# A change to a kernel

A Trainium2 kernel in raw Bass for eight cores. Each change is traced through the code before it is run; then its result is given, and at the end why.

## The reference

~~~python
import jax, jax.numpy as jnp
from jax import lax
import numpy as np
D_MODEL = 2048
BATCH = 8
SEQ = 2048
DEPTH = 4
CHUNK = 64
QBLK = 128
EPS = 1e-6
A_HEADS = 8
A_NOPE = 128
A_ROPE = 64
A_VDIM = 128
A_QLORA = 512
A_KVLORA = 256
ROPE_THETA = 10000.0
B_HEADS = 8
B_HDIM = 128
B_PREV = 8
B_BAND = (B_PREV + 1) * CHUNK
REL_CLIP = 128
SG_WIDTH = D_MODEL
SG_GROUPS = 8
SG_LEN = 128
A_WIDTH = A_HEADS * A_VDIM
B_WIDTH = B_HEADS * B_HDIM
AB_WIDTH = A_WIDTH + B_WIDTH
AB_IN = A_QLORA + A_KVLORA + A_ROPE + 3 * B_WIDTH + AB_WIDTH
N_EVEN = (DEPTH + 1) // 2
N_ODD = DEPTH // 2
kernel_name = "hybrid_mla_bandattn_gmlp_sandwich_adaln"
def rmsnorm(x, g):
    xf = x.astype(jnp.float32)
    y = xf * lax.rsqrt(jnp.mean(xf * xf, axis=-1, keepdims=True) + EPS)
    return y.astype(x.dtype) * g
def layernorm(x, g, b):
    xf = x.astype(jnp.float32)
    mu = jnp.mean(xf, axis=-1, keepdims=True)
    var = jnp.mean(jnp.square(xf - mu), axis=-1, keepdims=True)
    return ((xf - mu) * lax.rsqrt(var + EPS)).astype(x.dtype) * g + b
def rope(x, pos):
    half = x.shape[-1] // 2
    freqs = ROPE_THETA ** (-jnp.arange(half, dtype=jnp.float32) / half)
    ang = pos[:, None] * freqs[None, :]
    cos = jnp.cos(ang)[:, None, :].astype(x.dtype)
    sin = jnp.sin(ang)[:, None, :].astype(x.dtype)
    x1, x2 = x[..., :half], x[..., half:]
    return jnp.concatenate([x1 * cos - x2 * sin, x1 * sin + x2 * cos], axis=-1)
def chunk_causal_attention(q, k, v):
    bsz, s_len, h, dk = q.shape
    nb = s_len // QBLK
    scale = dk ** -0.5
    qb = q.reshape(bsz, nb, QBLK, h, dk).swapaxes(0, 1)
    kchunk = jnp.arange(s_len) // CHUNK
    def one(args):
        qi, i = args
        s = jnp.einsum('bqhd,bkhd->bhqk', qi, k, preferred_element_type=jnp.float32) * scale
        qchunk = (i * QBLK + jnp.arange(QBLK)) // CHUNK
        mask = kchunk[None, :] <= qchunk[:, None]
        p = jax.nn.softmax(jnp.where(mask, s, -jnp.inf), axis=-1)
        return jnp.einsum('bhqk,bkhd->bqhd', p.astype(v.dtype), v)
    o = lax.map(one, (qb, jnp.arange(nb)))
    return o.swapaxes(0, 1).reshape(bsz, s_len, h, v.shape[-1])
def chunk_band_attention(q, k, v, rel_table):
    bsz, s_len, h, d = q.shape
    nc = s_len // CHUNK
    scale = d ** -0.5
    pad = ((0, 0), (B_PREV * CHUNK, 0), (0, 0), (0, 0))
    kp = jnp.pad(k, pad)
    vp = jnp.pad(v, pad)
    rel = (B_PREV * CHUNK + jnp.arange(CHUNK))[:, None] - jnp.arange(B_BAND)[None, :]
    bias = rel_table[:, jnp.clip(rel, -REL_CLIP, REL_CLIP) + REL_CLIP].astype(jnp.float32)
    def one(i):
        qi = lax.dynamic_slice_in_dim(q, i * CHUNK, CHUNK, axis=1)
        kb = lax.dynamic_slice_in_dim(kp, i * CHUNK, B_BAND, axis=1)
        vb = lax.dynamic_slice_in_dim(vp, i * CHUNK, B_BAND, axis=1)
        s = jnp.einsum('bqhd,bkhd->bhqk', qi, kb, preferred_element_type=jnp.float32) * scale + bias[None]
        valid = (i - B_PREV) * CHUNK + jnp.arange(B_BAND) >= 0
        p = jax.nn.softmax(jnp.where(valid[None, None, None, :], s, -jnp.inf), axis=-1)
        return jnp.einsum('bhqk,bkhd->bqhd', p.astype(vb.dtype), vb)
    o = lax.map(one, jnp.arange(nc))
    return o.swapaxes(0, 1).reshape(bsz, s_len, h, d)
def mla_band_mixer(h, w_in, g_q, w_uq, g_kv, w_ukv, rel_table, w_out, pos):
    bsz, s_len, _ = h.shape
    z = h @ w_in
    o1 = A_QLORA
    o2 = o1 + A_KVLORA
    o3 = o2 + A_ROPE
    o4 = o3 + B_WIDTH
    o5 = o4 + B_WIDTH
    o6 = o5 + B_WIDTH
    cq, ckv, kr, bq, bk, bv, gate = jnp.split(z, [o1, o2, o3, o4, o5, o6], axis=-1)
    q = (rmsnorm(cq, g_q) @ w_uq).reshape(bsz, s_len, A_HEADS, A_NOPE + A_ROPE)
    q = jnp.concatenate([q[..., :A_NOPE], rope(q[..., A_NOPE:], pos)], axis=-1)
    kv = (rmsnorm(ckv, g_kv) @ w_ukv).reshape(bsz, s_len, A_HEADS, A_NOPE + A_VDIM)
    kr = rope(kr[:, :, None, :], pos)
    k = jnp.concatenate([kv[..., :A_NOPE], jnp.broadcast_to(kr, (bsz, s_len, A_HEADS, A_ROPE))], axis=-1)
    oa = chunk_causal_attention(q, k, kv[..., A_NOPE:]).reshape(bsz, s_len, A_WIDTH)
    shp = (bsz, s_len, B_HEADS, B_HDIM)
    ob = chunk_band_attention(bq.reshape(shp), bk.reshape(shp), bv.reshape(shp), rel_table)
    ob = ob.reshape(bsz, s_len, B_WIDTH)
    y = jnp.concatenate([oa, ob], axis=-1) * jax.nn.silu(gate)
    return y @ w_out
def spatial_gating_mixer(h, w_in, ln_g, ln_b, w_s, b_s, w_out):
    bsz, s_len, _ = h.shape
    u, v, gate = jnp.split(h @ w_in, 3, axis=-1)
    v = layernorm(v, ln_g, ln_b)
    n = s_len // SG_LEN
    dg = SG_WIDTH // SG_GROUPS
    v = v.reshape(bsz, n, SG_LEN, SG_GROUPS, dg)
    cpos = jnp.arange(SG_LEN) // CHUNK
    mask = cpos[None, :] <= cpos[:, None]
    ws = jnp.where(mask[None], w_s, jnp.zeros((), w_s.dtype))
    sv = jnp.einsum('gij,bnjgd->bnigd', ws, v) + b_s.T[:, :, None]
    y = u * sv.reshape(bsz, s_len, SG_WIDTH) * jax.nn.silu(gate)
    return y @ w_out
def setup_inputs(seed: int = 0) -> dict:
    key = jax.random.key(seed)
    ks = jax.random.split(key, 20)
    f32 = jnp.float32
    nrm = lambda k, shp, s: jax.random.normal(k, shp, f32) * s
    return {
        "x": nrm(ks[0], (BATCH, SEQ, D_MODEL), 1.0),
        "c": nrm(ks[1], (BATCH, D_MODEL), 1.0),
        "w_mod": nrm(ks[2], (DEPTH, D_MODEL, 3 * D_MODEL), 0.5 * D_MODEL ** -0.5),
        "b_mod": nrm(ks[3], (DEPTH, 3 * D_MODEL), 0.01),
        "g_pre": 1.0 + nrm(ks[4], (DEPTH, D_MODEL), 0.05),
        "g_post": 1.0 + nrm(ks[5], (DEPTH, D_MODEL), 0.05),
        "ab_w_in": nrm(ks[6], (N_EVEN, D_MODEL, AB_IN), D_MODEL ** -0.5),
        "a_g_q": 1.0 + nrm(ks[7], (N_EVEN, A_QLORA), 0.05),
        "a_w_uq": nrm(ks[8], (N_EVEN, A_QLORA, A_HEADS * (A_NOPE + A_ROPE)), A_QLORA ** -0.5),
        "a_g_kv": 1.0 + nrm(ks[9], (N_EVEN, A_KVLORA), 0.05),
        "a_w_ukv": nrm(ks[10], (N_EVEN, A_KVLORA, A_HEADS * (A_NOPE + A_VDIM)), A_KVLORA ** -0.5),
        "b_rel_bias": nrm(ks[11], (N_EVEN, B_HEADS, 2 * REL_CLIP + 1), 0.5),
        "ab_w_out": nrm(ks[12], (N_EVEN, AB_WIDTH, D_MODEL), AB_WIDTH ** -0.5),
        "sg_w_in": nrm(ks[13], (N_ODD, D_MODEL, 3 * SG_WIDTH), D_MODEL ** -0.5),
        "sg_ln_g": 1.0 + nrm(ks[14], (N_ODD, SG_WIDTH), 0.05),
        "sg_ln_b": nrm(ks[15], (N_ODD, SG_WIDTH), 0.01),
        "sg_w_s": nrm(ks[16], (N_ODD, SG_GROUPS, SG_LEN, SG_LEN), 0.5 * SG_LEN ** -0.5),
        "sg_b_s": 1.0 + nrm(ks[17], (N_ODD, SG_GROUPS, SG_LEN), 0.05),
        "sg_w_out": nrm(ks[18], (N_ODD, SG_WIDTH, D_MODEL), SG_WIDTH ** -0.5),
    }
def reference(x, c, w_mod, b_mod, g_pre, g_post, ab_w_in, a_g_q, a_w_uq, a_g_kv, a_w_ukv,
              b_rel_bias, ab_w_out, sg_w_in, sg_ln_g, sg_ln_b, sg_w_s, sg_b_s, sg_w_out):
    pos = jnp.arange(x.shape[1], dtype=jnp.float32)
    cs = jax.nn.silu(c)
    for l in range(DEPTH):
        mod = cs @ w_mod[l] + b_mod[l]
        shift, scale, gate = jnp.split(mod[:, None, :], 3, axis=-1)
        h = rmsnorm(x, g_pre[l]) * (1 + scale) + shift
        i = l // 2
        if l % 2 == 0:
            y = mla_band_mixer(h, ab_w_in[i], a_g_q[i], a_w_uq[i], a_g_kv[i], a_w_ukv[i],
                               b_rel_bias[i], ab_w_out[i], pos)
        else:
            y = spatial_gating_mixer(h, sg_w_in[i], sg_ln_g[i], sg_ln_b[i], sg_w_s[i],
                                     sg_b_s[i], sg_w_out[i])
        x = x + gate * rmsnorm(y, g_post[l])
    return x
~~~

## The kernel

This version passes the check below. Parts that the changes do not touch are left out, as marked.

~~~python
import numpy as np
from contextlib import ExitStack
import concourse.bass as bass
import concourse.mybir as mybir
from concourse.bass_utils import run_bass_kernel_spmd
F32 = mybir.dt.float32
BF16 = mybir.dt.bfloat16
AF = mybir.ActivationFunctionType
ALU = mybir.AluOpType
S = 2048
D = 2048
DEPTH = 4
# ... lines 13 to 34 left out
class Prog:
# ... lines 36 to 74 left out
    def op(self, eng, fn, r=(), w=(), wp=(), sig=True, dma=False):
# ... lines 76 to 81 left out
        if eng != "pe":
            xs = [t for t in (*r, *w, *wp) if t.psum]
# ... lines 84 to 96 left out
        else:
            xs = ()
# ... lines 99 to 162 left out
    def emit(self, eng, e):
        seen = {}
        for waits, fn, inc in self.stream[eng]:
            for k, v in waits.items():
                if seen.get(k, 0) >= v:
                    continue
# ... lines 169 to 174 left out
def build(depth=DEPTH):
    Tok.ALL = []
    nc = bass.Bass("TRN2", target_bir_lowering=False)
    def din(name, shape, dt=F32):
        return nc.dram_tensor(name, list(shape), dt, kind="ExternalInput").ap()
    def dscr(name, shape, dt):
        return nc.dram_tensor(name, list(shape), dt).ap()
    x_in = din("x", [S, D])
    ccol = din("ccol", [128, 16])
    w_mod = din("w_mod", [4, D, 6144])
    b_mod = din("b_mod", [4, 6144])
    g_pre = din("g_pre", [4, D])
    g_post = din("g_post", [4, D])
    ab_w_in = din("ab_w_in", [2, D, 5952])
# ... lines 189 to 204 left out
    XS = [dscr("XA", [S, D], F32), dscr("XB", [S, D], F32)]
    MODROW = dscr("MODROW", [4, 3, D], F32)
    VR = dscr("VR", [S, D], F32)
    es = ExitStack()
    with es:
        def sb(name, shape, dt):
            return es.enter_context(nc.sbuf_tensor(name, list(shape), dt))
        RG = [sb("RG0", [128, 32800], BF16), sb("RG1", [128, 32800], BF16)]
        G = [RG[r][:, 0:32768].rearrange("p (k t) -> p k t", t=2048) for r in range(2)]
        W = sb("W", [128, 16384], BF16)
        R = sb("R", [128, 11 * 2048 + 32], BF16)
        PS = es.enter_context(nc.psum_tensor("PS", [128, 4096], F32))
# ... lines 217 to 221 left out
        ccol_t = sb("ccol_t", [128, 16], F32)
        P = Prog(nc, es)
        GT = [[[Tok("G%d_%d_%d" % (r, k, t)) for t in range(16)] for k in range(16)] for r in range(2)]
# ... lines 225 to 228 left out
        PS_t = [Tok("PS%d" % i, psum=True) for i in range(8)]
        c_t = Tok("consts")
# ... lines 231 to 233 left out
        X_t = {id(XS[0]): [Tok("XA%d" % i) for i in range(16)], id(XS[1]): [Tok("XB%d" % i) for i in range(16)],
               id(out): [Tok("out%d" % i) for i in range(16)], id(x_in): [Tok("xin%d" % i) for i in range(16)]}
        MR_t = [[Tok("MR%d_%d" % (l, k)) for k in range(3)] for l in range(4)]
        VR_t = [Tok("VR%d" % i) for i in range(16)]
        def gt(r, ks, ts_):
            return [GT[r][k][t] for k in ks for t in ts_]
        T16 = range(16)
        def Rb(a, n):
            x = 32 if a >= 24 else 0
            assert a >= 24 or a + n <= 24
            return R[:, a * 512 + x:(a + n) * 512 + x]
        def Rf(a, n):
            return Rb(a, n).bitcast(F32)
        def RT(a, n):
            ks = []
            for k in range(a, a + n):
                if 16 <= k < 24:
                    ks += V_t[(k - 16) * 1024 // 1032:((k - 15) * 1024 - 1) // 1032 + 1]
                else:
                    ks.append(Rt[k])
            return list(dict.fromkeys(ks))
        def Wb(a, n):
            return W[:, a * 512:(a + n) * 512]
        def Wf(a, n):
            return Wb(a, n).bitcast(F32)
        def WT(a, n):
            return Wt[a:a + n]
        def bank(b):
            return PS[:, b * 512:(b + 1) * 512]
        def mm(o, lhsT, rhs, start, stop, r, w, sig, skip=False):
            if skip:
                P.op("pe", lambda e: e.matmul(o, lhsT, rhs, start=start, stop=stop, skip_group_check=True), r=r, w=w, sig=sig)
            else:
                P.op("pe", lambda e: e.matmul(o, lhsT, rhs, start=start, stop=stop), r=r, w=w, sig=sig)
        def act(o, i, func, r, w=(), wp=(), bias=None, scale=None, accum=None):
            kw = {}
            if bias is not None:
                kw["bias"] = bias
            if scale is not None:
                kw["scale"] = scale
            if accum is not None:
                kw["accum_out"] = accum
            P.op("act", lambda e: e.activation(out=o, in_=i, func=func, **kw), r=r, w=w, wp=wp)
        def ts(eng, o, i, s1, s2, op0, op1, r, w=(), wp=()):
# ... lines 278 to 281 left out
        def stt(eng, o, i0, sc, i1, op0, op1, r, w=(), wp=()):
            P.op(eng, lambda e: e.scalar_tensor_tensor(o, i0, sc, i1, op0, op1), r=r, w=w, wp=wp)
        def tt(eng, o, i0, i1, op, r, w=(), wp=()):
            P.op(eng, lambda e: e.tensor_tensor(o, i0, i1, op), r=r, w=w, wp=wp)
        def cp(eng, o, i, r, w=(), wp=()):
            P.op(eng, lambda e: e.tensor_copy(o, i), r=r, w=w, wp=wp)
        def recip(o, i, r, w=(), wp=()):
            P.op("dve", lambda e: e.reciprocal(o, i), r=r, w=w, wp=wp)
        def mset(eng, o, val, w=(), wp=()):
            P.op(eng, lambda e: e.memset(o, val), w=w, wp=wp)
        def dma(q, o, i, r=(), w=(), wp=()):
            P.op(q, lambda e: e.dma_start(out=o, in_=i), r=r, w=w, wp=wp, dma=True)
        def dmaT(o, i, r=(), w=(), wp=()):
            P.op("sp", lambda e: e.dma_start_transpose(out=o, in_=i), r=r, w=w, wp=wp, dma=True)
        rr = {"bank": 0, "st": 0}
        def nb():
            b = rr["bank"] % 8
            rr["bank"] += 1
            return b
# ... lines 301 to 304 left out
        def tile(t):
            return slice(t * 128, (t + 1) * 128)
        def rstd_of(c, s_, n, k=0):
            act(st[:, c + k + 1:c + k + 2], st[:, c + k:c + k + 1], AF.Sqrt, r=s_, w=s_, bias=EPS, scale=1.0 / n)
            recip(st[:, c + k + 2:c + k + 3], st[:, c + k + 1:c + k + 2], r=s_, w=s_)
            return st[:, c + k + 2:c + k + 3]
        def wload(view, src, toks):
            dma("pool", view, src.rearrange("(k p) c -> p k c", p=128), w=toks)
        def strip_rows(v):
            return v.rearrange("(j c) -> j c", c=512).unsqueeze(1).to_broadcast([4, 32, 512])
        def mod_load(l, k, s, buf, toks):
            wload(buf.rearrange("p (k c) -> p k c", c=2048), w_mod[l, s * 256:(s + 1) * 256, k * 2048:(k + 1) * 2048], toks)
        def mod_mm(l, k, s, buf, toks, b, gtile, gtoks):
            if gtile is None and s == 0:
                dma("sp", acc[:], strip_rows(b_mod[l, k * 2048:(k + 1) * 2048]), w=[acc_t])
            if gtile is not None and s == 3:
                dma("sp", gtile, strip_rows(b_mod[l, k * 2048:(k + 1) * 2048]), w=gtoks)
            bv = buf.rearrange("p (k c) -> p k c", c=2048)
            for q in range(2):
                kc = 2 * s + q
                for j in range(4):
                    mm(bank(b)[32 * j:32 * j + 32, :], csrep[:, kc * 32:kc * 32 + 32], bv[:, q, j * 512:(j + 1) * 512], q == 0, q == 1,
                       r=toks + [c_t], w=[PS_t[b]], sig=(q == 1))
            if gtile is not None and s == 0:
                cp("dve", acc[:], bank(b), r=[PS_t[b]], w=[acc_t])
            else:
                tt("dve", acc[:], acc[:], bank(b), ALU.add, r=[PS_t[b], acc_t], w=[acc_t])
            if gtile is not None and s == 5:
                tt("dve", acc[:], acc[:], gtile, ALU.add, r=[acc_t] + gtoks, w=[acc_t])
                if k:
                    dma("sp", gtile, strip_rows(g_pre[l] if k == 1 else g_post[l]), w=gtoks)
            if s == 7:
                res, rest = (acc[:], [acc_t]) if gtile is None else (gtile, gtoks)
                if k == 1:
                    stt("dve", gtile, acc[:], 1.0, gtile, ALU.add, ALU.mult, r=[acc_t] + gtoks, w=gtoks)
                elif k == 2:
                    tt("dve", gtile, acc[:], gtile, ALU.mult, r=[acc_t] + gtoks, w=gtoks)
                elif gtile is not None:
                    cp("dve", gtile, acc[:], r=[acc_t], w=gtoks)
                dma("sp", MODROW[l, k].rearrange("(j c) -> j c", c=512), res[0:128:32, :], r=rest, w=[MR_t[l][k]])
        def rep_row(v):
            return v.unsqueeze(0).to_broadcast([128, v.shape[0]])
        def consts():
            dma("sp", ccol_t[:], ccol[:, :], wp=[c_t])
            dma("sp", crep_t[:], crep[:, :], wp=[c_t])
            act(ccol_t[:], ccol_t[:], AF.Silu, r=[c_t], w=[c_t])
            cp("dve", csrep[:].rearrange("p (k c) -> p k c", c=32), ccol_t[:].unsqueeze(2).to_broadcast([128, 16, 32]), r=[c_t], w=[c_t])
        A_KB, B_KB = 8, 16
        HT_ = [("R", 40), ("W", 24)]
        def b3(v):
            return v.rearrange("p (a b) -> p a b", b=256)
        def xbuf(t, hx):
            k = (t + 2) % 3
            if k == 2:
                return b3(Wf(16, 8)), WT(16, 8)
            if hx is None:
                return b3(Rf(24 + 8 * k, 8)), RT(24 + 8 * k, 8)
            return G[hx][:, 8 * k:8 * k + 8, 1024:1536].bitcast(F32), gt(hx, range(8 * k, 8 * k + 8), range(8, 12))
        def htbuf(t):
            k, a = HT_[t % 2]
            return (Rb(a, 4), RT(a, 4)) if k == "R" else (Wb(a, 4), WT(a, 4))
        def load_ab(l):
            dma("sp", Rf(A_KB, 8), rep_row(MODROW[l, 1]), r=[MR_t[l][1]], w=RT(A_KB, 8))
            dma("sp", Rf(B_KB, 8), rep_row(MODROW[l, 0]), r=[MR_t[l][0]], w=RT(B_KB, 8))
        def h_scale(x, xt, ht, htt):
            c, s_ = newst()
# ... lines 371 to 378 stand in the diff
            def loadx(t):
                x, xt = xbuf(t, hx)
                dma("sp", x, b3(Xcur[tile(t), :]), r=[X_t[id(Xcur)][t]], w=xt)
            def chain_a(t):
                bs = 4 * (t % 2)
                ps = PS[:, bs * 512:(bs + 4) * 512]
                pt = PS_t[bs:bs + 4]
                x, xt = xbuf(t, hx)
                c, s_ = newst()
                act(G[yr][:, :, tile(t)], ps.rearrange("p (k c) -> p k c", c=128), AF.Square, r=pt, w=s_ + gt(yr, T16, [t]), accum=st[:, c:c + 1])
                rs = rstd_of(c, s_, D)
                stt("dve", ps, ps, rs, Rf(0, 8), ALU.mult, ALU.mult, r=s_ + RT(0, 8), w=pt)
                tt("dve", x, x, b3(ps), ALU.add, r=pt + xt, w=xt)
                dma("sp", b3(Xnext[tile(t), :]), x, r=xt, w=[X_t[id(Xnext)][t]])
            def chain_b(t):
                x, xt = xbuf(t, hx)
                ht, htt = htbuf(t)
                h_scale(x, xt, ht, htt)
                h_shift(x, xt, ht, htt, yr, t)
            loadx(0)
            dma("sp", Rf(0, 8), rep_row(MODROW[l, 2]), r=[MR_t[l][2]], w=RT(0, 8))
            loadx(1)
            loadx(2)
            if not last:
                load_ab(l + 1)
            for t in range(16):
                bs = 4 * (t % 2)
                for cg in corder:
                    for n in range(begun.get(cg, 0) if begun and t == 0 else 0, 16):
                        out_mm(yr, wout, t, cg, n, ym)
                chain_a(t)
                if last:
                    if t + 3 < 16:
                        loadx(t + 3)
                else:
                    if t >= 1:
                        chain_b(t - 1)
                        if t + 2 < 16:
                            loadx(t + 2)
            if not last:
                chain_b(15)
        def out_mm(yr, wout, t, cg, n, ym):
            b = 4 * (t % 2) + cg
            wv, wt = wout(cg, n)
            mm(bank(b), G[yr][:, ym[n], tile(t)], wv, n == 0, n == 15, r=[GT[yr][ym[n]][t]] + wt, w=[PS_t[b]], sig=(n == 15))
        YC = [0, 1, 2, 3, 4, 5, 6, 8, 9, 7, 10, 11, 12, 13, 14, 15]
        def load_lowrank_rows(i):
            dma("sp", Wf(28, 2), rep_row(a_g_q[i]), w=WT(28, 2))
            dma("sp", Wf(30, 1), rep_row(a_g_kv[i]), w=WT(30, 1))
        def load_lowrank_rest(i):
            wload(Wb(0, 10).rearrange("p (k c) -> p k c", c=320), ab_w_in[i, :, 512:832], WT(0, 10))
            for kc in range(4):
                dma("pool", Wb(12 + kc, 1).rearrange("p (h c) -> p h c", c=64),
                    a_w_uq[i, kc * 128:(kc + 1) * 128, :].rearrange("p (h c) -> p h c", c=192)[:, :, 128:192], w=WT(12 + kc, 1))
        def cq_tile(t, hr, yr, wcq, wcqt, late=None):
            b = nb()
            for kc in range(16):
                mm(bank(b), G[hr][:, kc, tile(t)], wcq[:, kc, :], kc == 0, kc == 15, r=[GT[hr][kc][t]] + wcqt(kc), w=[PS_t[b]], sig=(kc == 15))
            k = t % 6
            ch, q = 1 + k // 2, k % 2
            sg = G[yr][:, ch, q * 512:(q + 1) * 512]
            sgt = gt(yr, [ch], range(4 * q, 4 * q + 4))
# ... lines 441 to 443 left out
            stt("dve", sg, bank(b), rs, Wf(28, 2), ALU.mult, ALU.mult, r=[PS_t[b]] + s_ + WT(28, 2), w=sgt)
            def put():
                dmaT(G[yr][:, 12:16, tile(t)], sg, r=sgt, w=gt(yr, range(12, 16), [t]))
# ... lines 447 to 450 left out
        def ckv_pass(hr, yr):
            Y = G[yr]
            RC, RS = Rf(0, 4), Rf(4, 4)
            SG = (12, 14, 20, 22)
            def stage(t):
                a = SG[t % 4]
                return Rb(a, 2), RT(a, 2)
            for t in range(4):
                sv, svt = stage(t)
                mset("dve", sv[:, 832:960], 0.0, w=svt)
            def swap(v):
                return v[:, ::-1, :]
            def ckv(t):
                b = nb()
                for kc in range(16):
                    mm(bank(b)[:, 0:320], G[hr][:, kc, tile(t)], Wb(0, 10)[:, kc * 320:(kc + 1) * 320], kc == 0, kc == 15,
                       r=[GT[hr][kc][t]] + WT(0, 10), w=[PS_t[b]], sig=(kc == 15))
                sv, svt = stage(t)
                c, s_ = newst()
                tmp, tmt = Rf(36 + t % 2, 1), RT(36 + t % 2, 1)
# ... lines 471 to 474 left out
                tt("dve", tmp[:, 0:64], kr, RC[:, cs], ALU.mult, r=[PS_t[b]] + RT(0, 4), w=tmt)
                tt("dve", tmp[:, 64:128].rearrange("p (a c) -> p a c", c=32), swap(kr.rearrange("p (a c) -> p a c", c=32)),
                   RS[:, cs].rearrange("p (a c) -> p a c", c=32), ALU.mult, r=[PS_t[b]] + RT(4, 4), wp=tmt)
                stt("dve", sv[:, 512:768], bank(b)[:, 0:256], rs, Wf(30, 1), ALU.mult, ALU.mult, r=[PS_t[b]] + s_ + WT(30, 1), wp=svt)
                both = sv[:, 768:1024].rearrange("p (a c) -> p a c", c=64)[:, 0:4:3, :]
                tt("pool", both, tmp[:, 0:64].unsqueeze(1).to_broadcast([128, 2, 64]), tmp[:, 64:128].unsqueeze(1).to_broadcast([128, 2, 64]), ALU.add,
                   r=tmt, wp=svt)
            def qr(t):
                b = nb()
                for kc in range(4):
                    mm(bank(b), Y[:, 12 + kc, tile(t)], Wb(12 + kc, 1), kc == 0, kc == 3, r=[GT[yr][12 + kc][t]] + WT(12 + kc, 1), w=[PS_t[b]], sig=(kc == 3))
                sv, svt = stage(t)
                a1, a2 = 28 + 2 * (t % 2), 32 + 2 * (t % 2)
                m1, m1t, m2, m2t = Rf(a1, 2), RT(a1, 2), Rf(a2, 2), RT(a2, 2)
                cs = slice(t * 64, (t + 1) * 64)
                pv = bank(b).rearrange("p (h c) -> p h c", c=64)
                tt("dve", m1.rearrange("p (h c) -> p h c", c=64), pv, RC[:, cs].unsqueeze(1).to_broadcast([128, 8, 64]), ALU.mult,
                   r=[PS_t[b]] + RT(0, 4), w=m1t)
                pw = bank(b).rearrange("p (h a c) -> p h a c", a=2, c=32)[:, :, ::-1, :]
                tt("dve", m2.rearrange("p (h a c) -> p h a c", a=2, c=32), pw,
                   RS[:, cs].rearrange("p (a c) -> p a c", c=32).unsqueeze(1).to_broadcast([128, 8, 2, 32]), ALU.mult,
                   r=[PS_t[b]] + RT(4, 4), w=m2t)
                tt("pool", sv[:, 0:512], m1, m2, ALU.add, r=m1t + m2t, wp=svt)
                dmaT(Y[:, 4:12, tile(t)], sv, r=svt, w=gt(yr, range(4, 12), [t]))
# ... lines 499 to 501 left out
        def even_layer(i, l, hr, mods, lowrank, wout):
            yr = 1 - hr
            H, Y = G[hr], G[yr]
            w_in = ab_w_in[i]
            ROPE_C = [4, 5, 6, 7]
            yc = YC
            def ldg(n):
                a = 16 + 8 * (n % 2) if n < 8 else 16 + 4 * (n % 2)
                wload(Wb(a, 4).rearrange("p (k c) -> p k c", c=128), w_in[:, 3904 + n * 128:4032 + n * 128], WT(a, 4))
            def ldw(n):
                if n < 8:
                    a = 16 + 8 * (n % 2)
                    wload(Wb(a + 4, 1).rearrange("p (k c) -> p k c", c=128), a_w_uq[i, :, n * 192:n * 192 + 128], WT(a + 4, 1))
                    wload(Wb(a + 5, 1).rearrange("p (k c) -> p k c", c=256), a_w_ukv[i, :, n * 256:(n + 1) * 256], WT(a + 5, 1))
                else:
                    m, p = n - 8, n % 2
                    for a, c0 in ((4 * p, 832), (8 + 4 * p, 1856)):
                        wload(Wb(a, 4).rearrange("p (k c) -> p k c", c=128), w_in[:, c0 + m * 128:c0 + (m + 1) * 128], WT(a, 4))
            def ldv(p):
                wload(Wb(24, 8).rearrange("p (k c) -> p k c", c=256), w_in[:, 2880 + p * 256:2880 + (p + 1) * 256], WT(24, 8))
            def ldtb(m):
                a = 24 + 2 * (m % 2)
                v = Rf(a, 2)[:, 0:384]
                dma("sp", v, tb43[i, m], w=RT(a, 2))
                ts("dve", v, v, crep_t[:, i * 8 + m:i * 8 + m + 1], 128.0 ** 0.5, ALU.subtract, ALU.mult, r=RT(a, 2) + [c_t], w=RT(a, 2))
# ... lines 527 to 529 left out
            gate_done = set()
# ... lines 531 to 549 left out
            def evac(eng, o, b, cols, w):
                if eng == "act":
                    act(o, bank(b)[:, cols], AF.Copy, r=[PS_t[b]], w=w)
                else:
                    cp("dve", o, bank(b)[:, cols], r=[PS_t[b]], w=w)
# ... lines 555 to 570 left out
            def proj(nkc, wv, wt, rhs, tg, done):
                def one(kc):
                    def f(b, last):
                        rv, rt = rhs(kc, tg)
                        mm(bank(b), wv[:, kc, :], rv, kc == 0, last, r=wt + rt, w=[PS_t[b]], sig=last)
                    return f
                return group([(one(kc), 1.0) for kc in range(nkc)], done)
            def rhs_h(kc, tg):
                return H[:, kc, tg * 512:(tg + 1) * 512], gt(hr, [kc], range(4 * tg, 4 * tg + 4))
# ... lines 580 to 719 left out
            mq = list(mods)
# ... lines 721 to 724 left out
            def mbuf(k):
                if k < n_a:
                    a = 8 * (k % 2)
                    return Wb(a, 8), WT(a, 8)
                return RG[yr][:, 12 * 2048:14 * 2048], gt(yr, [12, 13], T16)
            def m_load():
                k = mstate["load"]
                mstate["load"] += 1
                buf, toks = mbuf(k)
                mod_load(*mq[k], buf, toks)
            def m_mm():
                k = mstate["mm"]
                mstate["mm"] += 1
                buf, toks = mbuf(k)
# ... lines 739 to 808 left out
            def pv_stage(x):
# ... lines 810 to 812 left out
                for j in range(c0 // 128, c1 // 128):
# ... lines 814 to 816 left out
                    mm(o, pt[:, j * 128:(j + 1) * 128], vv[:, kt, :], idx == 0 and j % 2 == 0, last, r=vt(kt) + ptt, w=[PS_t[b]],
                       sig=last or j == c1 // 128 - 1, skip=True)
# ... lines 819 to 841 left out
            def poll(n, hj):
# ... lines 843 to 849 left out
                elif len(mq) and 7 <= n <= 10:
                    third = n_head[n] // 3
# ... lines 852 to 916 left out
        def odd_layer(i, l, hr, mods, next_wcq):
# ... lines 918 to 924 left out
            wsT = Rb(40, 2).rearrange("p (g i) -> p g i", i=128)
            wst = RT(40, 2)
            raw = Rb(42, 2).rearrange("p (g j) -> p g j", j=128)
# ... lines 928 to 932 left out
            def tmpb():
                k = 2 * (tk["tmp"] % 3)
                tk["tmp"] += 1
                return Rf(k, 2), RT(k, 2)
            def setup(part):
                bsr, bsrt = Rf(8, 4), RT(8, 4)
                on, ont = Rb(24, 1)[:, 0:128], RT(24, 1)
                if part:
                    return setup2(bsr, bsrt, on, ont, part - 1)
                dma("sp", lng, lng_col[:, i * 16:(i + 1) * 16], w=lt)
                dma("sp", lnb, lnb_col[:, i * 16:(i + 1) * 16], wp=lt)
                dma("pool", raw, sg_w_s[i].rearrange("g i j -> i g j"), w=rawt)
                mset("dve", raw[0:64, :, 64:128], 0.0, wp=rawt)
                dmaT(wsT, Rb(42, 2), r=rawt, w=wst)
                dma("sp", bsr, rep_row(sg_b_s[i]), w=bsrt)
                mset("dve", on, 1.0, w=ont)
            def setup2(bsr, bsrt, on, ont, half):
                if True:
                    b = nb()
                    mm(bank(b), on, Rb(40, 2)[:, half * 512:(half + 1) * 512], True, True, r=ont + wst, w=[PS_t[b]], sig=True)
                    for j in range(8):
                        fc = half * 8 + j
                        g = fc // 2
                        stt("dve", E[:, fc, :], bank(b)[:, (g % 4) * 128:(g % 4 + 1) * 128], lnb[:, fc:fc + 1], bsr[:, g * 128:(g + 1) * 128],
                            ALU.mult, ALU.add, r=[PS_t[b]] + lt + bsrt, wp=Et)
            bank_st = [Tok("bst%d" % t) for t in range(16)]
            def v_tile(cg, t):
                b = nb()
                a = 16 * (cg % 2)
                wv = Wb(a, 16).rearrange("p (k c) -> p k c", c=512)
                for kc in range(16):
                    mm(bank(b), H[:, kc, tile(t)], wv[:, kc, :], kc == 0, kc == 15, r=gt(hr, [kc], [t]) + WT(a, 16), w=[PS_t[b]], sig=(kc == 15))
                s_, stt_ = tmpb()
                act(s_, bank(b), AF.Copy, r=[PS_t[b]], w=stt_)
                dma("sp", VR[tile(t), cg * 512:(cg + 1) * 512], s_, r=stt_, wp=[VR_t[t]])
                o = BST[:, t * 24 + cg * 6:t * 24 + cg * 6 + 6]
                P.op("dve", lambda e: e.bn_stats(o, bank(b)), r=[PS_t[b]], wp=[bank_st[t]])
                if cg == 3:
# ... lines 971 to 974 left out
                    act(st[:, c + 2:c + 3], st[:, c + 1:c + 2], AF.Sqrt, r=q_, w=q_, bias=EPS, scale=1.0)
                    recip(st2[:, 2 * t:2 * t + 1], st[:, c + 2:c + 3], r=q_, w=[st2_t[t]])
                    stt("dve", st2[:, 2 * t + 1:2 * t + 2], st[:, c:c + 1], -1.0, st2[:, 2 * t:2 * t + 1], ALU.mult, ALU.mult,
                        r=q_ + [st2_t[t]], w=[st2_t[t]])
            def v_load(t):
                a = 8 + 8 * (t % 2)
                dma("sp", Rf(a, 8), VR[tile(t), :], r=[VR_t[t]], w=RT(a, 8))
            def v_norm(t):
                a = 8 + 8 * (t % 2)
                va = 24 + 4 * (t % 2)
                act(Rb(va, 4), Rf(a, 8), AF.Identity, r=RT(a, 8) + [st2_t[t]], w=RT(va, 4), bias=st2[:, 2 * t + 1:2 * t + 2], scale=st2[:, 2 * t:2 * t + 1])
            ug_done = set()
            sv_done = set()
            def mix(t):
                va = 24 + 4 * (t % 2)
                for q in range(4):
                    b = nb()
                    for j in range(4):
                        fc = 4 * q + j
                        mm(bank(b)[:, j * 128:(j + 1) * 128], Rb(va, 4)[:, fc * 128:(fc + 1) * 128], wsT[:, fc // 2, :], True, True,
                           r=RT(va, 4) + wst, w=[PS_t[b]], sig=(j == 3))
# ... lines 996 to 998 left out
                    for fc in fcs:
                        j = fc - 4 * q
                        src = bank(b)[:, j * 128:(j + 1) * 128]
                        if fc in late:
                            if tmp is None:
                                tmp, tmt = tmpb()
                            stt("dve", tmp[:, j * 128:(j + 1) * 128], src, lng[:, fc:fc + 1], E[:, fc, :], ALU.mult, ALU.add,
                                r=[PS_t[b]] + lt + Et, wp=tmt)
                        else:
                            stt("dve", Y[:, fc, tile(t)], src, lng[:, fc:fc + 1], E[:, fc, :], ALU.mult, ALU.add,
                                r=[PS_t[b]] + lt + Et, w=gt(yr, [fc], [t]))
                    if late:
                        j0, j1 = late[0] - 4 * q, late[-1] - 4 * q + 1
                        yv = Y[:, 4 * q + j0:4 * q + j1, tile(t)]
                        yt = gt(yr, late, [t])
                        tt("pool", yv, tmp[:, j0 * 128:j1 * 128].rearrange("p (c t) -> p c t", t=128), yv, ALU.mult, r=tmt + yt, w=yt)
                sv_done.add(t)
            def pair_views(pr):
                a = 16 * (pr % 2)
                return (Wb(a, 8).rearrange("p (k c) -> p k c", c=256), WT(a, 8), Wb(a + 8, 8).rearrange("p (k c) -> p k c", c=256), WT(a + 8, 8))
            def pair_load(pr):
                u, ut, g, gtt = pair_views(pr)
                wload(u, w_in[:, pr * 256:(pr + 1) * 256], ut)
                wload(g, w_in[:, 4096 + pr * 256:4096 + (pr + 1) * 256], gtt)
            def unit(fc, tg):
# ... lines 1024 to 1026 left out
                bg = nb()
                bu = nb()
                for b, wv, wt in ((bg, g, gtt), (bu, u, ut)):
                    for kc in range(16):
                        mm(bank(b), wv[:, kc, cs], H[:, kc, rs], kc == 0, kc == 15, r=gt(hr, [kc], range(4 * tg, 4 * tg + 4)) + wt, w=[PS_t[b]], sig=(kc == 15))
# ... lines 1032 to 1035 left out
                if nd:
                    yv = Y[:, fc, tg * 512:tg * 512 + nd * 128]
                    yt = gt(yr, [fc], range(4 * tg, 4 * tg + nd))
                    tt("pool", sg[:, 0:nd * 128], sg[:, 0:nd * 128], yv, ALU.mult, r=sgt + yt, w=sgt)
                tt("dve", Y[:, fc, rs], bank(bu), sg, ALU.mult, r=[PS_t[bu]] + sgt, w=gt(yr, [fc], ts_))
                ug_done.add((fc, tg))
            mq = list(mods)
            state = {"load": 0, "mm": 0, "mix": 0, "vl": 0, "vn": 0}
            per = [2, 2, 2, 2, 2, 2, 2, 2, 3, 3, 2, 0]
            def next_weights(p):
                if p + 1 < 4:
                    wv_load(i, p + 1)
                elif p + 1 < 12:
# ... lines 1049 to 1051 left out
            def m_load(p):
# ... lines 1053 to 1056 left out
                state.setdefault("buf", []).append(a)
                mod_load(*mq[k], Wb(a, 8), WT(a, 8))
            def m_mm():
                k = state["mm"]
                state["mm"] += 1
                a = state["buf"].pop(0)
                mod_mm(*mq[k], Wb(a, 8), WT(a, 8), nb(), Rf(42, 2), RT(42, 2))
            SETUP = [(0, 6), (1, 2), (1, 5)]
            for p in range(12):
                nm = per[p] if mq else 0
# ... lines 1067 to 1073 left out
                for s in range(steps):
# ... lines 1075 to 1085 left out
                            setup(SETUP.index((p, s)))
                        if p == 3:
                            if s == 2:
                                v_load(0)
                                v_load(1)
                            if s >= 7 and s % 2 == 1:
                                v_norm((s - 7) // 2)
                                v_load((s - 7) // 2 + 2)
                                if s >= 9:
                                    mix((s - 9) // 2)
                                    state["mix"] += 1
                    else:
                        pr = p - 4
                        if p == 9 and s == 7:
                            wload(Rb(24, 16).rearrange("p (k c) -> p k c", c=512), sg_w_out[i, :, 1024:1536], RT(24, 16))
                        if pr < 7:
                            unit(2 * pr + s // 4, s % 4)
                        else:
                            unit(2 * pr + s % 2, s // 2)
                            if s == 0:
                                wload(Wb(0, 16).rearrange("p (k c) -> p k c", c=512), sg_w_out[i, :, 1536:2048], WT(0, 16))
                            if s % 2 == 1:
                                tg = s // 2
                                if tg < 2:
                                    wload(H[:, :, tg * 512:(tg + 1) * 512], sg_w_out[i, :, tg * 512:(tg + 1) * 512], gt(hr, T16, range(4 * tg, 4 * tg + 4)))
                                elif tg == 3 and next_wcq is not None:
                                    next_wcq(hr)
                        if state["mix"] < 16:
                            t = state["mix"]
                            if t + 1 < 16:
                                v_norm(t + 1)
                                if t + 3 < 16:
                                    v_load(t + 3)
                            mix(t)
                            state["mix"] += 1
                while todo:
                    m_mm()
                    todo -= 1
                    if todo == 0 and p < 11:
                        next_weights(p)
# ... lines 1126 to 1176 stand in the diff
            dma("sp", Rf(4, 4), ropes[:, :], w=RT(4, 4))
        def whole():
            startup()
            Xcur = x_in
            hr = 0
            for l in range(depth):
                yr = 1 - hr
                i = l // 2
                last = l + 1 == depth
                Xnext = out if last else XS[(l + 1) % 2]
                if l % 2 == 0:
                    mods = []
                    if l == 0:
                        mods += [(0, 2, s) for s in range(8)]
                    if not last:
                        mods += [(l + 1, k, s) for k in (1, 2, 0) for s in range(8)]
                    elif mods:
                        mods += [(0, 0, s) for s in range(8)]
                    if l:
                        late = []
                        for t in range(16):
                            cq_tile(t, hr, yr, G[yr][:, :, 1536:2048], lambda kc: gt(yr, [kc], range(12, 16)), late)
                        for f in late:
                            f()
                        dma("sp", Rf(0, 4), ropec[:, :], w=RT(0, 4))
                        dma("sp", Rf(4, 4), ropes[:, :], w=RT(4, 4))
                    def wo(cg, n):
                        return G[hr][:, n, cg * 512:(cg + 1) * 512], gt(hr, [n], range(4 * cg, 4 * cg + 4))
                    begun = even_layer(i, l, hr, mods, lambda: ckv_pass(hr, yr), wo)
                    if not last:
                        wv_load(i, 0)
                    boundary(l, yr, YC, wo, (0, 1, 2, 3), Xcur, Xnext, last, begun)
                else:
                    mods = [] if last else [(l + 1, k, s) for k in (1, 0, 2) for s in range(8)]
                    nw = None
                    if not last:
                        def nw(r):
                            wload(G[r][:, :, 1536:2048], ab_w_in[i + 1, :, 0:512], gt(r, T16, range(12, 16)))
                    odd_layer(i, l, hr, mods, nw)
                    if not last:
                        load_lowrank_rows(i + 1)
                    def wo(cg, n):
                        if cg < 2:
                            return G[hr][:, n, cg * 512:(cg + 1) * 512], gt(hr, [n], range(4 * cg, 4 * cg + 4))
                        if cg == 2:
                            return Rb(24 + n, 1), RT(24 + n, 1)
                        return Wb(n, 1), WT(n, 1)
                    boundary(l, yr, range(16), wo, (3, 2, 0, 1), Xcur, Xnext, last, odd=True)
                    if not last:
                        load_lowrank_rest(i + 1)
                hr = yr
# ... lines 1228 to 1230 left out
        for t in X_t[id(out)]:
            _merge(fin_, t.w)
        P.stream["sp"].append((fin_, None, None))
        with nc.Block() as block:
            @block.tensor
            def _(e):
                P.emit("pe", e)
            @block.scalar
            def _(e):
                P.emit("act", e)
            @block.vector
            def _(e):
                P.emit("dve", e)
            @block.gpsimd
            def _(e):
                P.emit("pool", e)
            @block.sync
            def _(e):
                P.emit("sp", e)
        build.stats = {e: len(s) for e, s in P.stream.items()}
    return nc
def _host_inputs(inputs, b):
# ... lines 1253 to 1276 left out
    d = {
        "x": x, "ccol": col(c),
        "w_mod": inputs["w_mod"], "b_mod": inputs["b_mod"],
        "g_pre": inputs["g_pre"], "g_post": inputs["g_post"],
        "ab_w_in": inputs["ab_w_in"], "a_g_q": inputs["a_g_q"], "a_w_uq": inputs["a_w_uq"],
# ... lines 1282 to 1289 left out
def kernel(**inputs):
# ... lines 1291 to 1304 left out
    res = run_bass_kernel_spmd(nc, in_maps, core_ids=list(range(8)))
    return np.stack([np.asarray(r["out"]) for r in res.results], axis=0).astype(np.float32)
~~~

## The check

Each version is built for the chip and then run in the instruction-level simulator with its race detector on. The run must end, and the outputs must be finite and agree with the reference within bounds. A version can fail by a data race, a semaphore race, a deadlock, NaN or inf, wrong values, a read of memory that it has not written, or a refusal by the build. The simulator fills memory that was never written with NaN and refuses most reads of bytes that still belong to an earlier tile.

## Change 1, to the kernel above

~~~diff
--- before.py
+++ after.py
@@ -371,8 +371,8 @@
             act(b3(ht), x, AF.Square, r=xt, w=s_ + htt, accum=st[:, c:c + 1])
             rs = rstd_of(c, s_, D)
             stt("dve", x, x, rs, b3(Rf(A_KB, 8)), ALU.mult, ALU.mult, r=xt + s_ + RT(A_KB, 8), w=xt)
-        def h_shift(x, xt, ht, htt, hr, t):
-            tt("dve", b3(ht), x, b3(Rf(B_KB, 8)), ALU.add, r=xt + RT(B_KB, 8), w=htt)
+        def h_shift(x, xt, ht, htt, hr, t, eng="dve"):
+            tt(eng, b3(ht), x, b3(Rf(B_KB, 8)), ALU.add, r=xt + RT(B_KB, 8), w=htt)
             dmaT(G[hr][:, :, tile(t)], ht, r=htt, w=gt(hr, T16, [t]))
         def boundary(l, yr, ym, wout, corder, Xcur, Xnext, last, begun=None, odd=False):
             hx = 1 - yr if odd else None
@@ -1126,51 +1126,87 @@
         def startup():
             hr, yr = 0, 1
             consts()
+            csb = Wb(24, 4).rearrange("p (k c) -> p k c", c=128)
+            cp("dve", csb, ccol_t[:].unsqueeze(2).to_broadcast([128, 16, 128]), r=[c_t], w=WT(24, 4))
+            one = Rf(0, 1)[0:1, 0:128]
+            mset("dve", one, 1.0, w=RT(0, 1))
+            bias = Wf(0, 16)[0:1, :]
+            dma("sp", bias, b_mod[0:1, 0:4096], w=WT(0, 16))
+            A, B = Rf(A_KB, 8), Rf(B_KB, 8)
+            dma("sp", B, rep_row(g_pre[0]), w=RT(B_KB, 8))
             xs = {}
             for t in range(16):
-                k = (6, 7, 0, 1)[t] if t < 4 else 2 + t % 4
+                if t in (8, 9):
+                    ks = range(8 * (t - 8), 8 * (t - 7))
+                    xs[t] = (G[hr][:, 8 * (t - 8):8 * (t - 7), 1536:2048].bitcast(F32), gt(hr, ks, range(12, 16)))
+                    continue
+                k = (6, 7, 0, 1, 2, 3, 4, 5, 0, 0, 2, 3, 4, 5, 2, 3)[t]
                 xs[t] = (b3(RG[yr][:, k * 4096:(k + 1) * 4096].bitcast(F32)), gt(yr, [2 * k, 2 * k + 1], T16))
             mq = [(0, k, s) for k in (1, 0) for s in range(8)]
             def mbuf(k):
                 j = k % 8
                 return RG[hr][:, j * 4096:(j + 1) * 4096], gt(hr, [2 * j, 2 * j + 1], T16)
-            def loadx(t):
+            def loadx(t, after=()):
                 x, xt = xs[t]
-                dma("sp", x, b3(x_in[tile(t), :]), r=[X_t[id(x_in)][t]], w=xt)
+                dma("sp", x, b3(x_in[tile(t), :]), r=[X_t[id(x_in)][t]] + list(after), w=xt)
+            def rows(k):
+                _, third, s = mq[k]
+                buf, toks = mbuf(k)
+                bs = 0 if third else 4
+                bv = buf.rearrange("p (k c) -> p k c", c=2048)
+                if s == 0:
+                    for j in range(4):
+                        mm(bank(bs + j), one, bias[:, third * 2048 + j * 512:third * 2048 + (j + 1) * 512], True, False,
+                           r=RT(0, 1) + WT(0, 16), w=[PS_t[bs + j]], sig=(j == 3))
+                for q in range(2):
+                    for j in range(4):
+                        mm(bank(bs + j), csb[:, 2 * s + q, :], bv[:, q, j * 512:(j + 1) * 512], False, s == 7 and q == 1,
+                           r=toks + WT(24, 4), w=[PS_t[bs + j]], sig=(q == 1 and j == 3))
             for k in range(8):
                 mod_load(*mq[k], *mbuf(k))
-            for t in range(8):
+            NP = 6
+            for t in range(NP):
                 loadx(t)
             load_lowrank_rows(0)
+            WCQ = Rb(28, 16).rearrange("p (k c) -> p k c", c=512)
+            junk, jt = Rb(4, 4), RT(4, 4)
+            def scale(t):
+                x, xt = xs[t]
+                h_scale(x, xt, junk, jt)
             for k in range(16):
-                mod_mm(*mq[k], *mbuf(k), nb(), Wf(24, 2), WT(24, 2))
+                rows(k)
                 if k == 7:
-                    dma("sp", Rf(A_KB, 8), rep_row(MODROW[0, 1]), r=[MR_t[0][1]], w=RT(A_KB, 8))
+                    stt("dve", A, PS[:, 0:2048], 1.0, B, ALU.add, ALU.mult, r=PS_t[0:4] + RT(B_KB, 8), w=RT(A_KB, 8))
                 if k + 8 < 16:
                     mod_load(*mq[k + 8], *mbuf(k + 8))
-            WCQ = Rb(28, 16).rearrange("p (k c) -> p k c", c=512)
-            wload(WCQ, ab_w_in[0, :, 0:512], RT(28, 16))
-            dma("sp", Rf(B_KB, 8), rep_row(MODROW[0, 0]), r=[MR_t[0][0]], w=RT(B_KB, 8))
-            load_lowrank_rest(0)
+                if k == 3:
+                    wload(WCQ, ab_w_in[0, :, 0:512], RT(28, 16))
+            for t in range(NP):
+                scale(t)
             HTS = [(Rb(24, 4), RT(24, 4)), (Wb(16, 4), WT(16, 4)), (Wb(20, 4), WT(20, 4))]
-            sc = set()
-            def scale(t):
-                if t in sc:
-                    return
-                sc.add(t)
-                x, xt = xs[t]
-                ht, htt = HTS[t % 3]
-                h_scale(x, xt, ht, htt)
-            for t in range(8):
-                scale(t)
+            after = mbuf(14)[1][:1]
+            for t in range(NP, 10):
+                loadx(t, after)
             for t in range(19):
                 if t < 16:
                     x, xt = xs[t]
                     ht, htt = HTS[t % 3]
-                    scale(t)
-                    h_shift(x, xt, ht, htt, hr, t)
-                    if 4 <= t < 12:
+                    if t == 0:
+                        tt("dve", b3(ht), x, b3(PS[:, 2048:4096]), ALU.add, r=xt + PS_t[4:8], w=htt)
+                        dmaT(G[hr][:, :, tile(t)], ht, r=htt, w=gt(hr, T16, [t]))
+                        act(B, PS[:, 2048:4096], AF.Copy, r=PS_t[4:8], w=RT(B_KB, 8))
+                    else:
+                        h_shift(x, xt, ht, htt, hr, t, "pool" if t % 3 else "dve")
+                    if NP <= t + 4 < 14:
+                        scale(t + 4)
+                    if t in (12, 13):
+                        scale(t + 2)
+                    if 4 <= t < 8:
+                        loadx(t + 6)
+                    elif t in (10, 11):
                         loadx(t + 4)
+                    if t == 5:
+                        load_lowrank_rest(0)
                 if t >= 3:
                     cq_tile(t - 3, hr, yr, WCQ, lambda kc: RT(28 + kc, 1))
             dma("sp", Rf(0, 4), ropec[:, :], w=RT(0, 4))
~~~

### Trace

1. The diff in order.
 - `h_shift` gains `eng`, default "dve".
 - `startup` adds `csb` (W 24..27), `one` (R slot 0), `bias` (W 0..15), and `g_pre[0]` loaded into B (R 16..23).
 - The `xs` table changes, with t=8,9 in `G[hr][..., 1536:2048]`.
 - `loadx` takes `after`.
 - `rows` replaces `mod_mm`, using banks 0..3 for third 1 and 4..7 for third 0.
 - A is formed by one `stt` from PSUM. The WCQ load moves to k==3. Scale scratch becomes `junk` (R 4..7).
 - t=0 adds the shift from PSUM and ACT copies it to B. Later shifts alternate between Pool and DVE. Scale, load and `load_lowrank_rest` positions move.

2. Shapes. `Wb(24,4)` has 2048 bf16, which is 16*128. `Wf(0,16)` has 4096 floats, matching `b_mod[0:1, 0:4096]`. `one` is [1,128] and each bias slice is [1,512], so K=1, M=128, N=512: exactly one 2 KiB bank. Third 1 takes bias columns 2048..4095, the same third that `mod_load` takes with `k * 2048`. Row pairing: `mod_load` places row s*256+q*128+p at (p,q), and `csb[:, 2*s+q, :]` is `ccol_t` column 2s+q. That is the pairing `csrep` used. The values match.

3. Does accumulation in PSUM survive? At s=0 each of four banks gets a start=True bias matmul writing all 128 partitions, then 16 start=False matmuls (s 0..7, q 0..1). The stop falls at s=7, q=1. The Trainium skill's PSUM page says `first_mm` clears bits only in its own bank and written quadrants, so four open groups in four banks do not disturb each other. The fp32 bias product and the bf16 products all accumulate as fp32. Nothing calls `nb()` in this span, so no other group enters these banks.

4. Are the banks announced complete? `sig=(q == 1 and j == 3)` signals only after bank bs+3, while banks bs..bs+2 carry unsignalled writes. The bookkeeping at lines 99 to 162 is left out. The reader at k==7 names `PS_t[0:4]`, including the signalled bank 3. The TensorE page states matmuls complete in program order, so bank 3's increment implies banks 0..2. The same holds for banks 4..7 at k=15. Buffer reads in q=0 are also unsignalled, with the signal of q=1, j=3 following.

5. Scale row. `stt("dve", A, PS[:, 0:2048], 1.0, B, ALU.add, ALU.mult)` gives (1+scale)*g_pre. It has one PSUM input and one SBUF input, which is legal. B was written by the `rep_row(g_pre[0])` DMA and is named in `r`. PE at that time continues to k=8, banks 4..7: disjoint.

6. Shift row. At t=0 DVE reads PS 2048:4096 and ACT then reads it to fill B. Could these two reads collide? The PSUM page says two readers of one bank collide as well. Line 83 collects psum tokens of every non-PE operation, reads included, as `xs`; the treatment of them is partly left out, but this is the kernel's printed provision for engine exclusion. B's write is ordered after the `stt` read of B through `RT(B_KB, 8)`. `h_shift` for t=1 names B as read, so it follows the ACT copy. t=0 never reads B.

7. Pool legality. For t=1,2,4,5 and so on, Pool runs tt on x (SBUF), B (SBUF) into ht (W 16..19 or 20..23). There is no PSUM operand; that is why t=0 stays on DVE. Each Q7 core stays on its own partitions, and preceding producers are reached through tokens. t%3==0 remains on DVE with R 24..27.

8. x buffers, by hand. Table: 6,7,0,1,2,3,4,5,(H),(H),2,3,4,5,2,3. Initial loads are t=0..5, then 6..9. At t=4, `loadx(10)` enters buffer 2 after `h_shift` of x4. At t=5, x11 follows x5 in buffer 3; at t=6, x12 follows x6; at t=7, x13 follows x7; at t=10, x14 follows x10; at t=11, x15 follows x11. Each is issued after its predecessor's last reader and carries the same tokens.

9. Is each tile scaled once, after load? Up front 0..5. The condition `NP <= t + 4 < 14` gives t=2..9, tiles 6..13. Then t=12,13 give 14,15. Tile 10 loads at t=4 and scales at t=6; tile 13 loads at 7, scales at 9; tile 14 loads at 10, scales at 12. All 16 are scaled once, before their shift.

10. Overlap with `cq_tile`. It stages in channels 1..3 of yr, buffers 0 and 1 (tiles 2,3), from t=3 on. Tile 0 stages in channel 1 (x2, shifted at t=2); tile 2 reaches channel 2 at t=5, after x3 at t=3. The transposes fill channels 12..15, buffers 6,7 (tiles 0,1). Buffers 2..5 span channels 4..11, untouched.

11. x8 and x9 in H. x8 covers channels 0..7, columns 1536..2047, tokens tiles 12..15; x9 covers channels 8..15. The mod buffers held these bytes, with tokens `gt(hr, [2j, 2j+1], T16)`, so the loads wait for rows k up to 11 and 15. The transposes of t=0..11 write columns below 1536. t=12 writes 1536 on, after x8 and x9 were read at t=8,9. `after` names channel 12 tile 0, written by mod load 14: only a delay.

12. Scratch. `junk` R 4..7 is disjoint from `one` and A; only ACT writes it, and the later `ropes` load names it. WCQ R 28..43 is loaded at k==3 into unused slots, clear of HT R 24..27. `load_lowrank_rest` at t=5 writes W 0..9 and 12..15 after the bias reads, its tokens inside `WT(0, 16)`. W 28..30 stays separate from `csb`.

13. Can queues close a cycle? Pool holds mod loads 8..15, each waiting on PE rows k, then the shifts. PE rows need only Pool loads ahead of them, the early SP bias load, and DVE's `csb` and `one`. SP's `loadx(8)` and `loadx(9)` wait on PE rows, which need nothing later from SP. At t=1, Pool waits for B from ACT, which waits on the t=0 DVE add and on x0's scale. No backward edge appears.

14. Removed work. `MODROW[0,1]` and `[0,0]` are no longer written. Their readers were the two removed DMAs; `load_ab(l + 1)` starts at layer 1, and layer 0's gate third still comes through mods (0,2,s). The first `nb()` of `cq_tile` now gives bank 0, as after sixteen calls before. Banks 4..7 are reached at `cq_tile(4)`, ordered behind the ACT copy by `PS_t`.

15. Weighing. The riskiest new access is the four-bank read after a single signal; in-order matmul completion and the signalled last bank close it. The second is the DVE then ACT read of banks 4..7, covered by the psum-token provision. No fault remains on the printed lines, so the forecast is a pass, with residual doubt in the hidden bookkeeping.

Verdict before the run: it passes the check (chance of passing: 87 in 100).

### Result

The version passed the check. It also gave the right result on a Trainium2 chip.

## Why change 1 passed

A near version gave wrong values:

~~~text
output 0 (8, 2048, 2048): relative error 1.413e-01 (under 2e-2 is asked for); farthest at (7, 1326, 303): 5.432054042816162 for -0.12912462651729584
~~~

From that version to this one:

~~~diff
--- before.py
+++ after.py
@@ -1198,8 +1198,12 @@
                     else:
                         h_shift(x, xt, ht, htt, hr, t, "pool" if t % 3 else "dve")
-                    if t + 4 >= NP and t + 4 < 16:
+                    if NP <= t + 4 < 14:
                         scale(t + 4)
-                    if 4 <= t < 10:
+                    if t in (12, 13):
+                        scale(t + 2)
+                    if 4 <= t < 8:
                         loadx(t + 6)
+                    elif t in (10, 11):
+                        loadx(t + 4)
                     if t == 5:
                         load_lowrank_rest(0)
~~~

The easiest break is slot reuse in `xs`: x10 and x14 share k=2, x11 and x15 share k=3. In the passing version `loadx(14)` is issued at t=10 and `loadx(15)` at t=11, each after that iteration's `h_shift`, the last reader of the old tile. `elif t in (10, 11)` keeps this right; `if t in (12, 13)` then scales tiles 14 and 15 after their loads and before their shifts.

The near version has `if 4 <= t < 10` with `loadx(t + 6)`. It therefore issues `loadx(14)` at t=8 and `loadx(15)` at t=9, after x10 and x11 were scaled (t=6, t=7) but before their shifts at t=10 and t=11. Those shifts read raw, unscaled x14 and x15. The tokens order every access, so the result is wrong finite numbers and no race. `scale(14)` at t=10 and `scale(15)` at t=11 came after those shifts and before the shifts of tiles 14 and 15, so the first layer's `h` for those two tiles was sound; their outputs still draw on the wrong tiles 10 and 11 through attention.

The message's farthest element, row 1326, lies in tile 10 (rows 1280 to 1407). The deciding rule comes from the code: tokens enforce the program's order, and do not check which tile a buffer holds.

The trace in hindsight. The forecast was right. Step 8 decided it: "at t=10, x14 follows x10; at t=11, x15 follows x11", with step 9's scale schedule (tile 14 loads at 10, scales at 12); recounted, both hold. Step 15 ranked the single-signal PSUM read and the DVE then ACT read first; the near run shows the load position was the fragile place. Steps 4 and 6 rested partly on left-out lines, the signal bookkeeping and the handling of `xs` in `op`. The simulator pass shows no race there in that run, and the chip gave the right result.

To carry over. When a change moves prefetches over a hand-written buffer table, list for each reused slot the load, scale and last read by iteration, and confirm that the next load is issued after the old tile's last read, because tokens only keep the order written.
